# A change to a kernel

A Trainium2 kernel in raw Bass. Each change is traced through the code before it is run; then its result is given, and at the end why.

## The inputs

From the reference program:

~~~python
D_MODEL = 1024
BATCH = 1
SEQ = 256
DEPTH = 2
N_MEM = 256
EPS = 1e-6
NEG = -1e30
NSA_HEAD_DIM = 64
NSA_HEADS = (D_MODEL // 2) // NSA_HEAD_DIM
NSA_KV_GROUPS = 2
NSA_Q_WIDTH = NSA_HEADS * NSA_HEAD_DIM
NSA_KV_WIDTH = NSA_KV_GROUPS * NSA_HEAD_DIM
L_CMP = 32
D_CMP = 16
CMP_HIDDEN = 2 * NSA_HEAD_DIM
L_SLC = 64
N_SLC_SEL = 16
WINDOW = 512
Q_BLOCK = 128
FORCE_BONUS = 1.0e3
SGU_WIDTH = D_MODEL // 4
SGU_GROUPS = 4
SGU_CHUNK = 128
POOL_WIDTH = D_MODEL // 4
POOL_WINDOWS = (2, 4, 8, 16)
N_BRANCH = 3
IN_SPLITS = (NSA_Q_WIDTH, 6 * NSA_KV_WIDTH, 3 * NSA_HEADS, 2 * SGU_WIDTH, POOL_WIDTH, N_BRANCH * D_MODEL)
IN_WIDTH = NSA_Q_WIDTH + 6 * NSA_KV_WIDTH + 3 * NSA_HEADS + 2 * SGU_WIDTH + POOL_WIDTH + N_BRANCH * D_MODEL
XA_HEADS = 4
XA_HEAD_DIM = 128
XA_WIDTH = XA_HEADS * XA_HEAD_DIM
PEER_HEADS = 8
PEER_KEYS = 128
PEER_EXPERTS = PEER_KEYS * PEER_KEYS
PEER_QDIM = 128
PEER_TOPK = 16
PEER_BLOCK = 128
kernel_name = "hybrid_nsa_sgu_pool_peer_block"
~~~

The reference program's inputs, by name, type and shape:

~~~text
x: float32 [1, 256, 1024]
mem: float32 [1, 256, 1024]
mix_norm: float32 [2, 1024]
w_in: float32 [2, 1024, 5144]
nsa_q_norm: float32 [2, 64]
nsa_k_norm: float32 [2, 3, 64]
cmp_pe: float32 [2, 2, 32, 64]
cmp_w1: float32 [2, 2, 32, 64, 128]
cmp_w2: float32 [2, 2, 128, 64]
sgu_ln_g: float32 [2, 256]
sgu_ln_b: float32 [2, 256]
sgu_w: float32 [2, 4, 128, 128]
sgu_b: float32 [2, 4, 128]
pool_w: float32 [2, 4, 64, 64]
pool_scale: float32 [2, 256]
lift_a: float32 [2, 512, 1024]
lift_b: float32 [2, 256, 1024]
lift_c: float32 [2, 256, 1024]
w_out: float32 [2, 1024, 1024]
xa_norm: float32 [2, 1024]
mem_norm: float32 [2, 1024]
xa_wq: float32 [2, 1024, 512]
xa_wk: float32 [2, 1024, 512]
xa_wv: float32 [2, 1024, 512]
xa_q_norm: float32 [2, 128]
xa_k_norm: float32 [2, 128]
xa_wo: float32 [2, 512, 1024]
ffn_norm: float32 [2, 1024]
peer_wq: float32 [2, 1024, 1024]
peer_keys1: float32 [2, 128, 64]
peer_keys2: float32 [2, 128, 64]
peer_u: float32 [2, 16384, 1024]
peer_v: float32 [2, 16384, 1024]
~~~

## The kernel

This version passes the check below. Parts that the changes do not touch are left out, as marked.

~~~python
from contextlib import ExitStack
import numpy as np
import concourse.bass as bass
from concourse import mybir
F32 = mybir.dt.float32
F32R = mybir.dt.float32r
BF16 = mybir.dt.bfloat16
U32 = mybir.dt.uint32
ALU = mybir.AluOpType
ACT = mybir.ActivationFunctionType
AX = mybir.AxisListType
P = 128
DEPTH, D, S, MEM = 2, 1024, 256, 256
EPS, NEG = 1e-6, -1e30
HEADS, DK, KVG = 8, 64, 2
PAIRS = HEADS // 2
L_CMP, D_CMP, CMP_HID = 32, 16, 128
N_CMP = (S - L_CMP) // D_CMP + 1
NP_ = 16
SGU_W, SGU_G, POOL_W = 256, 4, 256
# ... lines 21 to 23 left out
T = S // P
KD = D // P
COL = 512
# ... lines 27 to 49 left out
PARITY = {b: i % 2 for i, b in enumerate(BLOCKS)}
# ... lines 51 to 55 left out
UNITS = [(t, br, j) for t in range(T) for br in range(2) for j in range(PAIRS)]
# ... lines 57 to 85 left out
OWN = [("memx", T * D), ("xn", T * D), ("mk", T * 512), ("mv", T * 512), ("mkT", XH * MEM), ("zkv", T * 768),
       ("zp", T * POOL_W), ("gates", T * 3072), ("ng", T * 24), ("knd", T * 512), ("KV2", 4 * S), ("blk", 2 * 16 * 32),
# ... lines 88 to 90 left out
REUSE = {"zq": ("memx", 0), "sg": ("memx", 1024), "rawd": ("mk", 0), "dT": ("mk", 0), "o": ("knd", 0),
         "junk": ("kTm", 0), "merged": ("w1", 0), "xo": ("gates", 4096), "pq": ("gates", 0), "pqT": ("gates", 2048), "xring": ("gates", 0), "xpT": ("gates", 2048),
         "sring": ("KV2", 0), "pT": ("blk", 0), "yT": ("vn", 0), "vblk": ("lnrow", 0),
# ... lines 94 to 104 left out
class Signal:
    def __init__(self, sem, per, primed=0):
        self.sem, self.per, self.primed, self.sent = sem, per, primed, 0
    def value(self, layer, k):
        return layer * self.per + (k + self.primed)
def trunk(nc, x, mem, stream, cols, parb, parr, lnrow, zgw, consts, pm, tril, out):
    ctx = ExitStack()
    with ctx:
# ... lines 113 to 116 left out
        raw = sb("raw", [P, RAW, PER_CHUNK, COL])
        w_hi = sb("w_hi", [P, SLOTS, COL], F32R)
        w_lo = sb("w_lo", [P, SLOTS, COL], F32R)
# ... lines 120 to 136 left out
        def region(name, size, *dims):
            v = big[:, OFF[name]:OFF[name] + size]
            if not dims:
                return v
            names = "abcde"[:len(dims)]
            return v.rearrange(f"p ({' '.join(names)}) -> p {' '.join(names)}", **dict(zip(names[1:], dims[1:])))
        memx, xn, junk = (region(n, T * D, T, D) for n in ("memx", "xn", "junk"))
        mk, mv, zq, sg, ot, xo, tmp = (region(n, T * 512, T, 512) for n in ("mk", "mv", "zq", "sg", "o", "xo", "tmp"))
        mkT = region("mkT", XH * MEM, XH, MEM)
        zkv = region("zkv", T * 768, T, 6, 128)
        zp = region("zp", T * POOL_W, T, POOL_W)
        gates = region("gates", T * 3072, T, 3072)
# ... lines 149 to 155 stand in the diff
        pe = region("pe", 32, 2, 16)
        kTm = region("kTm", 2 * 4 * S, 2, KVG, 2, S)
        qT = region("qT", PAIRS * S, PAIRS, S)
        sring = region("sring", 1024, 2, 2, 256)
        pT = region("pT", 1024, 2, 4, 128)
        xring = region("xring", 2048, 4, 2, MEM)
        xsquare = region("xring", 1024, T, COL)
# ... lines 163 to 233 left out
        acc = ctx.enter_context(nc.psum_tensor("acc", [P, 4, COL], F32))
        aux = ctx.enter_context(nc.psum_tensor("aux", [P, 4, COL], F32))
# ... lines 236 to 248 left out
        PER = dict(
# ... lines 250 to 255 left out
            rawd_ready=1, qk_mean=1, qk_sqrt=1, knd_ready=1, qn_ready=1, blk_ready=1,
# ... lines 257 to 267 left out
        sig = {n: Signal(sem(n), per, PRIMED.get(n, 0)) for n, per in PER.items()}
# ... lines 269 to 281 left out
        def bank(name):
            return aux[:, turn[name][0], :]
        class Engine:
# ... lines 285 to 288 left out
            def wait(self, name, k=None):
                s = sig[name]
                self.e.wait_ge(s.sem, self.value(s, s.per if k is None else k))
            def wait_filled(self, use):
                b, j = turn[use]
                self.e.wait_ge(filled[b].sem, self.value(filled[b], j + 1))
# ... lines 295 to 306 left out
            def settle(self):
                self.e.sem_inc(settled, 1)
            def step(self, ins, name=None, drains=None, block=None):
                if drains is not None:
                    b, j = turn[drains]
                    ins.then_inc(drained[b].sem, 1)
                    drained[b].sent += 1
                    self.wait_drained(drains)
                elif block is not None:
                    s = sig[f"acc_free{BLOCKS.index(block) % 2}"]
                    ins.then_inc(s.sem, 1)
                    s.sent += 1
                    self.wait_block(block)
                elif name is not None:
                    s = sig[name]
                    ins.then_inc(s.sem, 1)
                    s.sent += 1
                    self.e.wait_ge(s.sem, self.value(s, s.sent))
                else:
                    self.n += 1
                    ins.then_inc(self.own, 1)
                    self.e.wait_ge(self.own, self.n)
# ... lines 329 to 333 left out
        def _(sp):
            sp.wait_ge(sig["mem_in"].sem, 32)
            sp.wait_ge(const_in, 16)
            with sp.Fori(0, DEPTH * CHUNKS // RAW) as i:
                for r in range(RAW):
                    sp.wait_ge(lo_ready, i * (RAW * PER_CHUNK) + (r + 1) * PER_CHUNK)
                    sp.dma_start(raw[:, r], stream[bass.ds(i * RAW + r, 1)].rearrange(
                        "o p (k c) -> p (o k) c", c=COL)).then_inc(chunk_in[r], 16)
            for r in range(SLOTS // PER_CHUNK):
                sp.wait_ge(lo_ready, DEPTH * PIECES + (r + 1) * PER_CHUNK)
                sp.dma_start(raw[:, r], stream[r:r + 1].rearrange("o p (k c) -> p (o k) c", c=COL)).then_inc(chunk_in[r], 16)
# ... lines 345 to 349 left out
        def _(pool):
            pool.sem_inc(lo_ready, HELD)
            with pool.Fori(0, DEPTH) as layer:
                for first, end in ((0, SHARED), (SHARED, PIECES)):
                    with pool.Fori(0, (end - first) // HELD) as i:
                        for k in range(HELD):
                            if first == SHARED and k == HELD - 1:
                                pool.wait_ge(lo_shared, layer * ((PIECES - SHARED) // HELD) + i + 1)
                                pool.wait_ge(lo_ready, layer * PIECES + i * HELD + (HELD + first + k))
                                pool.sem_inc(lo_ready, 1)
# ... lines 360 to 365 left out
        def _(act):
# ... lines 367 to 369 left out
            def memory_hi(a, i):
                a.wait_filled(f"mem_T{i}")
                src = bank(f"mem_T{i}").rearrange("p (k t) -> p k t", t=S)
                for k in range(2):
                    kt = 2 * i + k
                    a.step(nc.scalar.activation(h_hi[:, kt, :], src[:, k, :], ACT.Copy,
# ... lines 376 to 391 left out
            with act.Fori(0, DEPTH) as layer:
# ... lines 393 to 397 left out
                def hi(n, late=False):
                    for _ in range(n):
                        k = done[0]
                        hi_piece(k, layer * TURNS + (k // PER_TURN + 1) * 16, layer * PIECES + (k + 1))
                        done[0] += 1
                        for m in range(5):
                            if done[0] == LAST[f"z_m{m}"] + SLOTS:
                                due.append(m)
                                if not late:
                                    read_gates(due.pop())
                def read_gates(m):
                    b = f"z_m{m}"
                    a.wait_pieces(LAST[b])
                    for t in range(T):
                        a.step(nc.scalar.activation(gates[:, t, m * COL:(m + 1) * COL], acc[:, PARITY[b] * 2 + t, :],
                                                    ACT.Tanh, scale=0.5), block=b if t == T - 1 else None)
                def hi_T(name, k0, nk, gain=1.0):
                    a.wait_filled(name)
                    src = bank(name).rearrange("p (k t) -> p k t", t=S)
                    for k in range(nk):
                        scale = gain if isinstance(gain, float) else col[:, gain + k:gain + k + 1]
                        a.step(nc.scalar.activation(rows_of(name[:2], k0)[0][:, k0 + k, :], src[:, k, :], ACT.Copy,
                                                    scale=scale), "hi_T" if k == nk - 1 else None)
                def half_squares(n):
                    for t in range(T):
                        a.step(nc.scalar.activation(junk[:, t, 0:COL], X[:, t, n * COL:(n + 1) * COL], ACT.Square,
# ... lines 424 to 428 left out
                for t in range(T):
                    hi(1)
# ... lines 431 to 435 left out
                hi(2)
                root(factors, "x_mean", "x_sqrt", 1)
                params = sig["params"].sem
                for name, size, src in (("zgw", 256, zgw), ("w1", 4256, parb), ("sgw", 896, parr)):
                    act.dma_start(big[:, OFF[name]:OFF[name] + size],
                                  src[bass.ds(layer, 1)].rearrange("o p c -> p (o c)")).then_inc(params, 16)
                    hi(1)
                act.dma_start(lnr, lnrow[bass.ds(layer, 1)].broadcast_to((P, 512))).then_inc(params, 16)
                hi(1)
                act.dma_start(trl, tril).then_inc(params, 16)
                hi(1)
                act.dma_start(big[:, OFF["pm"]:OFF["pm"] + 1536], pm).then_inc(params, 16)
                hi(1)
                for i in range(2):
                    hi_T(f"mix_T{i}", 2 * i, 2, C_MIX + 2 * i)
                hi(3)
                a.wait_pieces(14)
                hi_T("mix_T2", 4, 2, C_MIX + 4)
                hi(2)
                a.wait_pieces(16)
# ... lines 456 to 463 stand in the diff
                           block="z_sgu" if t == T - 1 else None)
                a.wait_filled("zg_p")
                a.step(nc.scalar.activation(zg_parts, bank("zg_p")[:, 0:S], ACT.Copy), drains="zg_p")
                hi(2)
                root(mvr[:, :, 1], "ln_mean", "ln_sqrt")
                hi(4)
                a.wait_filled("hid_p")
                a.step(nc.scalar.activation(hid_parts, bank("hid_p")[:, 0:CMP_HID], ACT.Copy), drains="hid_p")
                a.wait_filled("hid")
                a.step(nc.scalar.activation(hidT[:, :, :, 0:N_CMP], bank("hid")[:, 0:64].rearrange(
                    "p (c g n) -> p c g n", c=2, g=2)[:, :, :, 0:N_CMP], ACT.Gelu_apprx_tanh), drains="hid")
                a.wait_filled("zg")
                a.step(nc.scalar.activation(ng, bank("zg")[:, 0:48].rearrange("p (t c) -> p t c", t=T), ACT.Tanh,
                                            scale=0.5),
                       drains="zg")
                hi(3)
                a.wait("kc_mean")
                a.step(nc.scalar.activation(ssk[0:32], ssk[0:32], ACT.Sqrt), "kc_sqrt")
                hi(7, True)
                for u, (t, br, j) in enumerate(UNITS):
                    w = P * (t + 1)
                    a.wait("s_ready", u + 1)
                    for h in range(2):
                        a.step(nc.scalar.activation(sring[:, u % 2, h, 0:w], sring[:, u % 2, h, 0:w], ACT.Exp,
                                                    bias=nmx[:, u % 2, h:h + 1],
                                                    accum_out=sums[:, (t * 2 + br) % 2, 2 * j + h:2 * j + h + 1]),
                               "p_exp" if h == 1 else None)
                    if due:
# ... lines 492 to 498 left out
                    hi(2, u < len(UNITS) - 1)
# ... lines 500 to 502 left out
                hi(2)
                for i in range(2):
                    hi_T(f"br_T{i}", 2 * i, 2, 0.5)
                hi(10)
                for n in range(2):
                    for i in (2 * n, 2 * n + 1):
                        hi_T(f"mg_T{i}", 2 * i, 2, 0.5)
                    hi((8, 10)[n])
                for n in range(2):
                    for i in (2 * n, 2 * n + 1):
                        hi_T(f"xa_T{i}", 2 * i, 2, C_XA + 2 * i)
                    if n == 1:
                        hi(2)
                    a.wait_block(f"out{n}")
                    half_squares(n)
                    hi((3, 2)[n])
                root(ssx, "x_mean", "x_sqrt", 2)
                hi(3)
# ... lines 521 to 526 left out
                for t in range(T):
                    a.wait_filled(f"xq_T{t}")
                    a.step(nc.scalar.activation(xqT[:, :, t * P:(t + 1) * P], bank(f"xq_T{t}").rearrange("p (h s) -> p h s", h=XH),
                                                ACT.Copy, scale=col[:, C_XQN:C_XQN + 1]), drains=f"xq_T{t}")
                root(ssh[:, 0:8], "xq_mean", "xq_sqrt")
                a.step(nc.scalar.activation(st[:, 96:97], ident[:, 0:1], ACT.Exp))
                for u, (t, j) in enumerate(XUNITS):
                    a.wait("xs_ready", u + 1)
                    for h in range(2):
                        a.step(nc.scalar.activation(xring[:, u, h, :], bank(f"xs{u}")[:, h * MEM:(h + 1) * MEM],
                                                    ACT.Exp, scale=ssh[:, 4 * t + 2 * j + h:4 * t + 2 * j + h + 1], bias=xmx[:, u, h:h + 1],
                                                    accum_out=sums[:, t, 2 * j + h:2 * j + h + 1]),
                               **(dict(drains=f"xs{u}") if h else {}))
                for i in range(2):
                    hi_T(f"xo_T{i}", 2 * i, 2)
                hi(6)
                for n in range(2):
                    for i in (2 * n, 2 * n + 1):
                        hi_T(f"fu_T{i}", 2 * i, 2, C_FFN + 2 * i)
                    if n == 1:
                        hi(2)
                    a.wait_block(f"xo{n}")
                    half_squares(n)
                    hi((3, 2)[n])
                root(ssx, "x_mean", "x_sqrt", 3)
                hi(3)
                for i in range(2):
                    hi_T(f"ff_T{i}", 2 * i, 2, C_FFN + 2 * i)
                hi(6)
                a.wait_pieces(LAST["pq1"] - 2)
                hi_T("ff_T2", 4, 2, C_FFN + 4)
                hi(2)
# ... lines 559 to 561 left out
                def key_rows(i, key):
                    at = slice(key, key + 1) if isinstance(i, int) else bass.ds(i * 4 + key, 1)
                    return experts[:, at, :].rearrange("p o t -> p (o t)")
                def key_out(i, key):
                    if key < HALF:
                        act.wait_ge(used, layer * PIECES + i * 8 + (PROJ + SLOTS + 2 * (key + 1)))
                        rows = acc[:, (key + 2) % 4, 0:S]
                    else:
                        act.wait_ge(sig["u_sum"].sem, layer * (KEYS - HALF) + i * 4 + (key + 1 - HALF))
                        rows = key_rows(i, key)
                    nc.scalar.activation(key_rows(i, key), rows, ACT.Gelu_apprx_tanh).then_inc(sig["u_out"].sem, 1)
# ... lines 573 to 576 left out
                for k0, k1 in ((0, EXP_AT), (EXP_AT, HALF), (HALF, KEYS)):
                    if k0 < HALF:
                        a.step(nc.scalar.activation(tblw, tblw, ACT.Gelu_apprx_tanh))
                    if k0 == 0:
                        hi(2)
# ... lines 582 to 602 left out
                for end in (HALF, LOAD_AT) + tuple(k + 2 for k in MEM_AT) + (KEYS,):
# ... lines 604 to 614 left out
                    while key < end:
                        hi(1)
                        key_hi(0, key)
                        hi(1)
# ... lines 619 to 632 left out
                hi(SLOTS)
# ... lines 634 to 636 left out
        def _(pe_):
            pe_.sem_inc(used, SLOTS)
            pe_.wait_ge(const_in, 16)
            def memory_T(e, i):
# ... lines 641 to 647 left out
                filled[b].sent += 1
# ... lines 649 to 652 left out
            with pe_.Fori(0, DEPTH) as layer:
# ... lines 654 to 656 left out
                def fill(ins, use):
                    b, _ = turn[use]
                    ins.then_inc(filled[b].sem, 1)
                    filled[b].sent += 1
                def transposes(use, sources, waited=False):
                    if not waited:
                        e.wait_bank_free(use)
                    at = 0
                    for src in sources:
                        rows = src.shape[0]
                        ins = pe_.transpose(bank(use)[:, at:at + rows], src, ident[0:rows, 0:rows])
                        at += rows
                    fill(ins, use)
                def rows_T(uses, src, k0=0):
                    for i, use in enumerate(uses):
                        transposes(use, [src[:, t, k * P:(k + 1) * P] for k in (k0 + 2 * i, k0 + 2 * i + 1)
                                         for t in range(T)])
                piece_block = [(b, k, pieces_of(b)) for b, k in ORDER]
                def rows_there(tag, kt):
                    if (tag, kt // 2) not in waited:
                        waited.add((tag, kt // 2))
                        if (tag, kt) == ("br", 6):
# ... lines 679 to 681 left out
                def take(n):
                    for _ in range(n):
                        b, k, depth = piece_block[done[0]]
                        if k == 0:
                            i = BLOCKS.index(b)
                            s = sig[f"acc_free{i % 2}"]
                            pe_.wait_ge(s.sem, s.value(layer, i // 2))
                        pe_.wait_ge(lo_ready, layer * PIECES + (HELD + done[0] + 1))
                        slot = done[0] % SLOTS
                        tag, first = ROWS.get(b.rstrip("01"), ("mix", 0))
                        kt = first + k
                        rows_there(tag, kt)
                        r_hi, r_lo = rows_of(tag, kt)
                        for t in range(T):
                            dst = acc[:, PARITY[b] * 2 + t, :]
                            ts = slice(t * P, (t + 1) * P)
                            pe_.matmul(dst, r_hi[:, kt, ts], w_hi[:, slot, :], start=(k == 0), stop=False)
                            pe_.matmul(dst, r_hi[:, kt, ts], w_lo[:, slot, :], start=False, stop=False)
                            ins = pe_.matmul(dst, r_lo[:, kt, ts], w_hi[:, slot, :], start=False, stop=(k == depth - 1))
                        ins.then_inc(used, 1)
                        done[0] += 1
                for n in range(T):
                    e.wait("layer_free", n - 1)
                    take((8, 3)[n])
                e.wait("xn_ready", 1)
                rows_T([f"mix_T{i}" for i in range(4)], xn)
                take(21)
# ... lines 709 to 715 stand in the diff
                    for part in range(2):
                        for j in range(4):
                            k = 4 * r + j
                            ins = pe_.matmul(bank("zg_p")[32 * j:32 * j + 32, 0:S], zgr[:, k, :],
# ... lines 720 to 732 stand in the diff
                take(3)
                e.wait("blk_ready")
                e.wait_bank_free("hid_p")
                for r in range(L_CMP // 4):
                    for j in range(4):
                        c, lp = j // 2, (j % 2) * (L_CMP // 4) + r
                        ins = pe_.matmul(bank("hid_p")[32 * j:32 * j + 32, 0:CMP_HID], blk[:, c, lp, :, :].rearrange("p g n -> p (g n)"),
                                         w1[:, c, lp, :], start=(r == 0), stop=(r == L_CMP // 4 - 1))
                fill(ins, "hid_p")
                for t in range(T):
                    use = f"pool_d{t}"
                    e.wait_bank_free(use)
                    for m in range(2):
                        for c in range(t + 1):
                            for half in range(2):
                                g = 2 * m + half
                                ins = pe_.matmul(bank(use)[half * DK:(half + 1) * DK, m * P:(m + 1) * P],
                                                 zp[:, t - c, g * DK:(g + 1) * DK], pmx[:, 2 if c else t, g, :],
                                                 start=(c == 0), stop=(c == t))
                    fill(ins, use)
                e.wait_drained("hid_p")
                e.wait_bank_free("hid")
                fill(pe_.matmul(bank("hid")[:, 0:64], hid_parts, fold, start=True, stop=True), "hid")
                e.wait_drained("zg_p")
                e.wait_bank_free("zg")
                for t in range(T):
# ... lines 759 to 765 stand in the diff
                                start=True, stop=True), "cmp_k")
# ... lines 767 to 773 stand in the diff
                for g in range(SGU_G):
                    cs = slice(g * 64, (g + 1) * 64)
                    ins = pe_.matmul(bank("mixed").rearrange("p (t c) -> p t c", t=T)[:, :, cs], sgw[:, g, :], vn[:, :, cs],
                                     start=True, stop=True)
                fill(ins, "mixed")
                e.wait_drained("pool_d1")
                e.wait_bank_free("pool_y")
                for m in range(2):
                    ins = pe_.matmul(bank("pool_y")[:, m * S:(m + 1) * S], pw[:, m, :], dT[:, m, :], start=True, stop=True)
                fill(ins, "pool_y")
                take(2)
                e.wait("kcd_ready")
# ... lines 786 to 792 stand in the diff
                    e.wait_bank_free(f"s{u}")
                    fill(pe_.matmul(bank(f"s{u}")[:, 0:2 * w], qT[:, j, t * P:(t + 1) * P], kTm[:, br, j // 2, :, 0:w],
                                    start=True, stop=True), f"s{u}")
                e.wait_drained("q_T1")
                e.wait_drained("kn_T1")
                scores(0)
                scores(1)
# ... lines 800 to 807 left out
                for u, (t, br, j) in enumerate(UNITS):
                    if u == len(UNITS) - 1:
                        rows_T(["br_T2"], ob)
                    take(1)
# ... lines 812 to 815 left out
                    take(1)
# ... lines 817 to 820 left out
                    for h in range(2):
                        for c in range(t + 1):
                            at = (2 * j + h) * DK
                            g = j // 2
                            ins = pe_.matmul(bank(use)[:, at:at + DK], pT[:, u % 2, h * (t + 1) + c, :],
                                             zkv[:, c, 3 + 2 * br, g * DK:(g + 1) * DK], start=(c == 0), stop=(c == t))
# ... lines 827 to 836 left out
                take(2)
                e.wait("o_ready")
                rows_T(["br_T0", "br_T1"], ot)
                take(10)
                for n in range(2):
                    e.wait("merged_ready", n + 1)
                    rows_T([f"mg_T{i}" for i in (2 * n, 2 * n + 1)], merged, 4 * n)
                    take((8, 10)[n])
                for n in range(2):
                    e.wait_block(f"out{n}")
                    rows_T([f"xa_T{i}" for i in (2 * n, 2 * n + 1)], X, 4 * n)
                    take((4, 6)[n])
# ... lines 849 to 939 left out
                for t in range(T):
                    if t:
                        first_keys(3, 1)
                    for i in range(2):
                        for f in range(2):
                            e.wait_bank_free(f"ps{t}_{2 * i + f}")
# ... lines 946 to 1016 left out
        def _(dve):
            V = nc.vector
            dve.wait_ge(const_in, 16)
            for n, v in PRIMED.items():
                if n != "layer_free":
                    dve.sem_inc(sig[n].sem, v)
            for d in drained:
                dve.sem_inc(d.sem, 1)
            dve.sem_inc(sig["layer_free"].sem, PRIMED["layer_free"])
            def memory_lo(d, i):
                d.wait("mem_hi", i + 1)
                src = bank(f"mem_T{i}").rearrange("p (k t) -> p k t", t=S)
                for k in range(2):
                    kt = 2 * i + k
                    ins = V.scalar_tensor_tensor(out=h_lo[:, kt, :], in0=src[:, k, :], scalar=col[:, C_MEM + kt:C_MEM + kt + 1],
                                                 in1=h_hi[:, kt, :].bitcast(F32), op0=ALU.mult, op1=ALU.subtract)
                    if k:
                        d.step(ins, drains=f"mem_T{i}")
# ... lines 1035 to 1041 left out
            first.step(V.tensor_reduce(msq, xn, AX.X, ALU.add))
            first.step(V.tensor_scalar(msq, msq, 1.0 / D, EPS, ALU.mult, ALU.add))
# ... lines 1044 to 1046 left out
            with dve.Fori(0, DEPTH) as layer:
# ... lines 1048 to 1051 left out
                def lo_T(name, k0, nk, gain=1.0, src=None):
# ... lines 1053 to 1055 left out
                    if src is None:
                        src = bank(name).rearrange("p (k t) -> p k t", t=S)
                    for k in range(nk):
                        dst, hi = r_lo[:, k0 + k, :], r_hi[:, k0 + k, :].bitcast(F32)
                        g = gain if isinstance(gain, float) else col[:, gain + k:gain + k + 1]
                        ins = stt(dst, src[:, k, :], g, hi, ALU.mult, ALU.subtract)
                        if k < nk - 1:
                            d.step(ins)
                        elif name in turn:
                            d.step(ins, drains=name)
                        else:
                            d.step(ins, name)
                def mean(v, n, name):
                    d.step(V.tensor_scalar(v, v, 1.0 / n, EPS, ALU.mult, ALU.add), name)
                def rows_norm(v, src, dst, name):
                    for t in range(T):
                        d.step(V.tensor_scalar(dst[:, t, :], src[:, t, :], v[:, t:t + 1], None, ALU.mult),
                               name if t == T - 1 else None)
                def read_block(b, dsts, scale=None):
                    d.wait_pieces(LAST[b])
                    n = len(dsts)
                    for i, (t, c0, c1, dst) in enumerate(dsts):
                        src = acc[:, PARITY[b] * 2 + t, c0:c1]
                        ins = V.tensor_copy(dst, src) if scale is None else \
                            V.tensor_scalar(dst, src, scale[:, t:t + 1], None, ALU.mult)
                        d.step(ins, block=b if i == n - 1 else None)
# ... lines 1082 to 1087 left out
                for br in range(2):
                    for h in range(2):
                        d.step(V.memset(kTm[(1 - h) * DK:(2 - h) * DK, br, :, h, :], 0.0))
                halves = ident.rearrange("p (c a n) -> p c a n", c=2, a=2)
                d.step(V.tensor_tensor(fold.rearrange("p (c n) -> p c n", c=2), halves[:, :, 0, :], halves[:, :, 1, :], ALU.add))
# ... lines 1093 to 1095 left out
                d.step(V.memset(blk, 0.0))
                read_block("mem_k", [(t, 0, COL, mk[:, t, :]) for t in range(T)], ssm)
# ... lines 1098 to 1102 left out
                d.step(V.tensor_reduce(ssh[:, 0:8], tmph, AX.X, ALU.add))
# ... lines 1104 to 1106 left out
                read_block("mem_v", [(t, 0, COL, mv[:, t, :]) for t in range(T)], ssm)
                d.wait("mk_sqrt")
                d.step(V.reciprocal(ssh[:, 0:8], ssh[:, 0:8]))
                d.step(V.tensor_tensor(mkh, mkh, ssh[:, 0:8].unsqueeze(2).broadcast_to((P, 8, XD)), ALU.mult), "mk_n")
                d.wait("params")
                d.step(V.tensor_tensor(sgw, sgw, trl.unsqueeze(1).broadcast_to((P, SGU_G, P)), ALU.mult), "sgw_ready")
                zkf = zkv.rearrange("p t c d -> p t (c d)")
                read_block("z_q", [(t, 0, COL, zq[:, t, :]) for t in range(T)])
                read_block("z_kv0", [(t, 0, COL, zkf[:, t, 0:COL]) for t in range(T)])
                for i in range(2):
# ... lines 1117 to 1124 stand in the diff
                zqh = zq.rearrange("p t (h c) -> p (t h) c", c=DK)
                tq = tmp.rearrange("p t (h c) -> p (t h) c", c=DK)
# ... lines 1127 to 1138 stand in the diff
                    for br in range(2):
                        r = ssh[:, 16 + 4 * br + 2 * t:18 + 4 * br + 2 * t].unsqueeze(2).unsqueeze(3).broadcast_to((P, 2, 2, DK))
                        src = zkv[:, t, 2 + 2 * br, :].rearrange("p (g c) -> p g c", g=2).unsqueeze(2).broadcast_to((P, 2, 2, DK))
                        d.step(V.tensor_tensor(knd[:, t, br], src, r, ALU.mult), "knd_ready" if t and br else None)
                d.step(V.tensor_tensor(zqh, zqh, ssh[:, 0:16].unsqueeze(2).broadcast_to((P, 16, DK)), ALU.mult), "qn_ready")
                d.wait_block("z_sgu")
                for t in range(T):
# ... lines 1146 to 1165 stand in the diff
                    v = bank(use).rearrange("p (g s) -> p g s", g=2)
                    for h in range(2):
                        ps = slice(h * DK, (h + 1) * DK)
                        ins = V.tensor_scalar(kTm[ps, br, :, h, :], v[ps], col[ps, C_KN + 1 + br:C_KN + 2 + br], None, ALU.mult)
                        if h:
                            d.step(ins, drains=use)
                        else:
                            d.step(ins)
                for i in range(2):
                    use = f"q_T{i}"
                    d.wait_filled(use)
                    d.step(V.tensor_scalar(qT[:, 2 * i:2 * i + 2, :], bank(use).rearrange("p (j s) -> p j s", j=2),
                                           col[:, C_QN:C_QN + 1], None, ALU.mult), drains=use)
                d.wait("ln_sqrt")
                d.step(V.reciprocal(mvr[:, :, 1], mvr[:, :, 1]))
                for t in range(T):
# ... lines 1182 to 1184 left out
                    d.step(V.tensor_tensor(vn[:, t, :], vn[:, t, :], lnr[:, 256:512], ALU.add), "vn_ready" if t else None)
                d.wait_drained("hid")
                d.step(V.tensor_copy(hid_rep[:, :, :, 0:N_CMP],
                                     hidT[:, 1, :, 0:N_CMP].unsqueeze(2).broadcast_to((P, 2, 4, N_CMP))), "hidrep")
                for t in range(T):
                    use = f"pool_d{t}"
                    d.wait_filled(use)
                    d.step(V.tensor_copy(dT[:, :, t * P:(t + 1) * P], bank(use)[:, 0:S].rearrange("p (m s) -> p m s", m=2)),
                           drains=use)
                d.wait_filled("cmp_k")
                d.step(V.tensor_copy(kcs[0:32], bank("cmp_k")[0:32, 0:DK]), drains="cmp_k")
                d.step(V.tensor_tensor(kcq[0:32], kcs[0:32], kcs[0:32], ALU.mult))
                d.step(V.tensor_reduce(ssk[0:32], kcq[0:32], AX.X, ALU.add))
                mean(ssk[0:32], DK, "kc_mean")
                d.wait_filled("cmp_v")
                d.step(V.tensor_tensor(vblk.rearrange("p (h c) -> p h c", h=8),
                                       bank("cmp_v")[:, 0:DK].unsqueeze(1).broadcast_to((P, 8, DK)),
                                       bmask.unsqueeze(2).broadcast_to((P, 8, DK)), ALU.mult), drains="cmp_v")
                d.wait("kc_sqrt")
                d.step(V.reciprocal(ssk[0:32], ssk[0:32]))
                d.step(V.tensor_scalar(kcd[0:32], kcs[0:32].unsqueeze(1).broadcast_to((32, 2, DK)), ssk[0:32], None, ALU.mult),
                       "kcd_ready")
                d.wait_filled("mixed")
                for t in range(T):
                    for g in range(SGU_G):
                        cs = slice(g * 64, (g + 1) * 64)
                        at = t * SGU_W + g * 64
                        ins = stt(ob[:, t, cs], bank("mixed")[:, at:at + 64], col[:, C_SB + g:C_SB + g + 1], sg[:, t, cs],
                                  ALU.add, ALU.mult)
                        if t == T - 1 and g == SGU_G - 1:
                            d.step(ins, drains="mixed")
                        else:
                            d.step(ins)
                sig["ob_ready"].sent += 1
                dve.sem_inc(sig["ob_ready"].sem, 1)
                d.wait_filled("pool_y")
                for m in range(2):
                    ins = V.tensor_scalar(yT[:, m, :], bank("pool_y")[:, m * S:(m + 1) * S],
                                          col[:, C_PSC + m:C_PSC + m + 1], None, ALU.mult)
                    if m:
                        d.step(ins, drains="pool_y")
# ... lines 1226 to 1229 left out
                for h in range(2):
                    ps = slice(h * DK, (h + 1) * DK)
                    ins = V.tensor_scalar(KcB[ps, :, h, 0:N_CMP], kct[ps, :, 0:N_CMP], col[ps, C_KN:C_KN + 1], None, ALU.mult)
                    if h:
                        d.step(ins, drains="kc_T")
                    else:
                        d.step(ins)
                def unit_scores(u):
                    t, br, j = UNITS[u]
                    w = P * (t + 1)
                    use = f"s{u}"
                    mask = (cmask[:, P:2 * P] if t == 0 else cmask).unsqueeze(1).broadcast_to((P, 2, w))
                    d.wait_filled(use)
                    d.step(stt(sring[:, u % 2, :, 0:w], bank(use)[:, 0:2 * w].rearrange("p (h s) -> p h s", h=2), DK ** -0.5,
                               mask, ALU.mult, ALU.add), drains=use)
# ... lines 1245 to 1247 left out
                for t in range(T):
                    ins = stt(sc[:, t], bank("cmp_s")[:, t * P:(t + 1) * P].rearrange("p (h n) -> p h n", h=8), DK ** -0.5,
                              cneg[:, t, :].unsqueeze(1).broadcast_to((P, 8, 16)), ALU.mult, ALU.add)
                    if t:
                        d.step(ins, drains="cmp_s")
# ... lines 1253 to 1255 left out
                cmb = cmx.unsqueeze(2).broadcast_to((P, 16, 16))
                d.step(V.tensor_reduce(cmx, scf, AX.X, ALU.max))
                d.step(V.tensor_tensor(scf, scf, cmb, ALU.subtract), "cs_ready")
                def combine(use, t, k, weights, first, done=None):
                    d.step(V.reciprocal(coef, weights))
                    d.step(stt(coef, ng[:, t, k:24:3], 1.0, coef, ALU.add, ALU.mult))
                    d.wait_filled(use)
                    dst = (ot if first else tmp)[:, t, :].rearrange("p (h c) -> p h c", h=8)
                    d.step(V.tensor_tensor(dst, bank(use).rearrange("p (h c) -> p h c", h=8),
                                           coef.unsqueeze(2).broadcast_to((P, 8, DK)), ALU.mult), drains=use)
# ... lines 1266 to 1269 left out
                for u, (t, br, j) in enumerate(UNITS):
# ... lines 1271 to 1273 left out
                    d.step(V.tensor_copy(pT[:, u % 2, 0:n, :], bank(use)[:, 0:n * P].rearrange("p (n s) -> p n s", n=n)), drains=use)
# ... lines 1275 to 1281 left out
                    if u == 1:
                        d.wait_filled("pc_T")
                        d.step(V.tensor_copy(pcT, bank("pc_T")[:, 0:256].rearrange("p (t s) -> p t s", t=2)), drains="pc_T")
# ... lines 1285 to 1352 left out
                def x_probs(u):
                    use = f"xp_T{u}"
                    d.wait_filled(use)
                    d.step(V.tensor_copy(xpT[:, u], bank(use).rearrange("p (n s) -> p n s", n=4)), drains=use)
# ... lines 1357 to 1362 left out
                for t in range(T):
# ... lines 1364 to 1366 left out
                    d.step(V.tensor_tensor(xo[:, t, :].rearrange("p (h c) -> p h c", h=4),
                                           bank(f"xo_{t}").rearrange("p (h c) -> p h c", h=4),
                                           coef[:, 0:4].unsqueeze(2).broadcast_to((P, 4, XD)), ALU.mult),
                           drains=f"xo_{t}")
                    sig["xo_ready"].sent += 1
                    dve.sem_inc(sig["xo_ready"].sem, 1)
# ... lines 1373 to 1380 left out
                for i in range(4):
                    use = f"pq_T{i}"
                    d.wait_filled(use)
                    d.step(V.tensor_copy(pqT[:, 2 * i:2 * i + 2, :], bank(use).rearrange("p (j s) -> p j s", j=2)), drains=use)
                d.step(V.tensor_copy(ranks, iota16.unsqueeze(1).unsqueeze(3).broadcast_to((P, 2, TOPK, PH))))
                for t in range(T):
                    for i in range(4):
                        use = f"ps{t}_{i}"
                        d.wait_filled(use)
                        d.step(V.tensor_copy(rs[t][:, 4 * (i // 2):4 * (i // 2) + 4, i % 2, :],
                                             bank(use).rearrange("p (h k) -> p h k", h=4)), drains=use)
# ... lines 1392 to 1440 left out
                d.step(V.tensor_copy(slot_b, slot_cols[:, 1]), drains="slot_T0")
                d.wait_filled("slot_T1")
                rest = bank("slot_T1")[:, 0:S]
                for c in range(PARTS):
                    ins = V.tensor_copy(slot_parts[:, :, c, :], rest.unsqueeze(2).broadcast_to((P, S, 2)))
                    if c == PARTS - 1:
                        d.step(ins, drains="slot_T1")
# ... lines 1448 to 1484 left out
                def key_sum(i, key):
                    dve.wait_ge(used, layer * PIECES + i * 8 + (PROJ + SLOTS + 2 * (key + 1)))
                    at = slice(key, key + 1) if isinstance(i, int) else bass.ds(i * 4 + key, 1)
                    V.tensor_reduce(experts[:, at, :].rearrange("p o t -> p (o t)"),
                                    acc[:, (key + 2) % 4, :].rearrange("p (n s) -> p s n", n=2),
                                    AX.X, ALU.add).then_inc(sig["u_sum"].sem, 1)
                def weighted(i, q):
                    src = experts[:, bass.ds(i * 4 + q, 1), :].rearrange("p o t -> p (o t)")
# ... lines 1493 to 1566 left out
        for s in filled + drained:
            assert s.sent == s.per, ([f.sent for f in filled], [f.sent for f in drained], n_uses)
# ... lines 1569 to 1651 left out
~~~

## The check

Each version is built for the chip and then run in the instruction-level simulator with its race detector on. The run must end, and the outputs must be finite and agree with the reference within bounds. A version can fail by a data race, a semaphore race, a deadlock, NaN or inf, wrong values, a read of memory that it has not written, or a refusal by the build. The simulator fills memory that was never written with NaN and refuses most reads of bytes that still belong to an earlier tile.

## Change 1, to the kernel above

~~~diff
--- before.py
+++ after.py
@@ -149,7 +149,6 @@
         ng = region("ng", T * 24, T, 24)
         rawd = region("rawd", T * 512, T, 4, 2, DK)
         knd = region("knd", T * 512, T, 2, KVG, 2, DK)
-        KV2 = region("KV2", 4 * S, 4, S)
         blk = region("blk", 1024, 2, 16, 2, 16)
         w1 = region("w1", 4096, 2, 16, 128)
         w2 = region("w2", 128, 2, DK)
@@ -456,8 +455,9 @@
                 hi_T("mix_T3", 6, 2, C_MIX + 6)
                 hi(4)
                 root(ssh[:, 0:8], "mk_mean", "mk_sqrt")
-                hi(29)
+                hi(24)
                 root(ssh, "qk_mean", "qk_sqrt")
+                hi(5)
                 a.wait_pieces(LAST["z_sgu"])
                 for t in range(T):
                     a.step(nc.scalar.activation(sg[:, t, :], acc[:, PARITY["z_sgu"] * 2 + t, :], ACT.Gelu_apprx_tanh),
@@ -709,7 +709,11 @@
                 e.wait("mk_n")
                 for i in range(2):
                     transposes(f"mk_T{i}", [mk[:, t, h * XD:(h + 1) * XD] for h in (2 * i, 2 * i + 1) for t in range(T)])
-                take(16)
+                take(8)
+                e.wait("rawd_ready")
+                for i in range(2):
+                    transposes(f"raw_T{i}", [rawd[:, t, cg, :, :] for cg in (2 * i, 2 * i + 1) for t in range(T)])
+                take(8)
                 e.wait("params")
                 e.wait_bank_free("zg_p")
                 for r in range(KD // 4):
@@ -720,13 +724,9 @@
                                              rows_of("mix", k)[part][:, k, :].bitcast(F32), start=(r == 0 and part == 0),
                                              stop=(r == KD // 4 - 1 and part == 1))
                 fill(ins, "zg_p")
-                e.wait("rawd_ready")
-                for i in range(2):
-                    transposes(f"raw_T{i}", [rawd[:, t, cg, :, :] for cg in (2 * i, 2 * i + 1) for t in range(T)])
                 e.wait("knd_ready")
                 for br in range(2):
                     transposes(f"kn_T{br}", [knd[:, t, br, g, :, :] for g in range(KVG) for t in range(T)])
-                take(3)
                 e.wait("qn_ready")
                 for i in range(2):
                     transposes(f"q_T{i}", [zq[:, t, j * P:(j + 1) * P] for j in (2 * i, 2 * i + 1) for t in range(T)])
@@ -759,7 +759,7 @@
                     ins = pe_.matmul(bank("zg")[:, t * 24:(t + 1) * 24], zg_parts[:, t * P:(t + 1) * P], zg_fold,
                                      start=True, stop=True)
                 fill(ins, "zg")
-                take(3)
+                take(4)
                 e.wait_drained("hid")
                 e.wait_bank_free("cmp_k")
                 fill(pe_.matmul(bank("cmp_k")[0:32, 0:DK], hidT[:, 0, :, :], w2[:, 0, :],
@@ -767,7 +767,7 @@
                 e.wait("hidrep")
                 e.wait_bank_free("cmp_v")
                 fill(pe_.matmul(bank("cmp_v")[:, 0:DK], hid_rep, w2[:, 1, :], start=True, stop=True), "cmp_v")
-                take(3)
+                take(4)
                 e.wait("sgw_ready")
                 e.wait("vn_ready")
                 e.wait_bank_free("mixed")
@@ -786,7 +786,7 @@
                 e.wait_bank_free("kc_T")
                 e.settle()
                 transposes("kc_T", [kcd[0:32]], waited=True)
-                take(2)
+                take(3)
                 def scores(u):
                     t, br, j = UNITS[u]
                     w = P * (t + 1)
@@ -1117,8 +1117,6 @@
                     d.wait_filled(f"mk_T{i}")
                     d.step(V.tensor_scalar(mkT[:, 2 * i:2 * i + 2, :], bank(f"mk_T{i}").rearrange("p (h m) -> p h m", h=2),
                                            col[:, C_XKN:C_XKN + 1], None, ALU.mult), drains=f"mk_T{i}")
-                read_block("z_kv1", [(t, 0, 256, zkf[:, t, COL:768]) for t in range(T)]
-                           + [(t, 256, COL, zp[:, t, :]) for t in range(T)])
                 for t in range(T):
                     src = zkv[:, t, 0:2, :].rearrange("p c (g d) -> p (c g) d", g=2).unsqueeze(2).broadcast_to((P, 4, 2, DK))
                     d.step(V.tensor_copy(rawd[:, t], src), "rawd_ready" if t else None)
@@ -1127,12 +1125,32 @@
                 d.step(V.tensor_tensor(tq, zqh, zqh, ALU.mult))
                 d.step(V.tensor_reduce(ssh[:, 0:16], tq, AX.X, ALU.add))
                 for br in range(2):
+                    if br:
+                        read_block("z_kv1", [(t, 0, 256, zkf[:, t, COL:768]) for t in range(T)]
+                                   + [(t, 256, COL, zp[:, t, :]) for t in range(T)])
                     kk = zkv[:, :, 2 + 2 * br, :].rearrange("p t (g c) -> p t g c", g=2)
                     tk = tmp[:, 0, 0:256].rearrange("p (t g c) -> p t g c", t=2, g=2)
                     d.step(V.tensor_tensor(tk, kk, kk, ALU.mult))
                     d.step(V.tensor_reduce(ssh[:, 16 + 4 * br:20 + 4 * br].rearrange("p (t g) -> p t g", t=2), tk,
                                            AX.X, ALU.add))
                 mean(ssh, DK, "qk_mean")
+                for c in range(2):
+                    use = f"raw_T{c}"
+                    d.wait_filled(use)
+                    rows = bank(use).rearrange("p (g n l r) -> p g l n r", g=KVG, l=8, r=2)
+                    for lh in range(2):
+                        for r in range(2):
+                            ps = slice(r * DK, (r + 1) * DK)
+                            lp = slice(8 * lh, 8 * lh + 8)
+                            ins = V.tensor_tensor(blk[ps, c, lp, :, 0:N_CMP].rearrange("p l g n -> p g l n"),
+                                                  rows[ps, :, :, lh:lh + N_CMP, r],
+                                                  pe[ps, c, lp].unsqueeze(1).unsqueeze(3).broadcast_to((DK, KVG, 8, N_CMP)), ALU.add)
+                            if lh and r:
+                                d.step(ins, drains=use)
+                            else:
+                                d.step(ins)
+                sig["blk_ready"].sent += 1
+                dve.sem_inc(sig["blk_ready"].sem, 1)
                 d.wait("qk_sqrt")
                 d.step(V.reciprocal(ssh, ssh))
                 for t in range(T):
@@ -1146,20 +1164,6 @@
                     d.step(V.bn_stats(bns[:, t, :], sg[:, t, SGU_W:2 * SGU_W]))
                     d.step(V.bn_aggr(mvr[:, t, :], bns[:, t, :]))
                 d.step(V.tensor_scalar(mvr[:, :, 1], mvr[:, :, 1], 1.0, EPS, ALU.mult, ALU.add), "ln_mean")
-                for i in range(2):
-                    use = f"raw_T{i}"
-                    d.wait_filled(use)
-                    v = bank(use).rearrange("p (c s) -> p c s", c=2)
-                    d.step(V.tensor_copy(KV2[0:DK, 2 * i:2 * i + 2, :], v[0:DK]))
-                    d.step(V.tensor_copy(KV2[DK:P, 2 * i:2 * i + 2, 0:S - 1], v[DK:P, :, 1:S]), drains=use)
-                k2 = KV2.rearrange("p c (n l r) -> p l c n r", l=8, r=2)
-                for c in range(2):
-                    for lh in range(2):
-                        for g in range(KVG):
-                            src = k2[:, :, 2 * c + g, lh:lh + N_CMP, 0]
-                            add = pe[:, c, 8 * lh:8 * lh + 8].unsqueeze(2).broadcast_to((P, 8, N_CMP))
-                            d.step(V.tensor_tensor(blk[:, c, 8 * lh:8 * lh + 8, g, 0:N_CMP], src, add, ALU.add),
-                                   "blk_ready" if c and lh and g else None)
                 for br in range(2):
                     use = f"kn_T{br}"
                     d.wait_filled(use)
~~~

### Trace

1. Hunks in the diff's order.
   - The KV2 view goes; its columns stay under `sring`.
   - ACT: `hi(29)` becomes `hi(24)`, root of `ssh`, `hi(5)`.
   - PE: `take(16)` becomes `take(8)`, the raw_T0/raw_T1 transposes, `take(8)`.
   - PE: the raw_T block after zg_p goes, and so does the `take(3)` before `e.wait("qn_ready")`.
   - PE: the takes after zg, after cmp_v and after kc_T become 4, 4, 3 (from 3, 3, 2).
   - DVE: the z_kv1 read moves between the two `br` sums of squares.
   - DVE: blk is built straight from PSUM banks raw_T0/raw_T1, before `d.wait("qk_sqrt")`; blk_ready becomes a sem_inc.
   - DVE: the old KV2/blk block goes.

2. Does rawd read anything not yet written? z_kv0 writes `zkf[:, t, 0:COL]`, which is 512 columns, components 0 to 3 of 128. rawd reads components 0:2. For br=0, `kk` reads component 2; for br=1 it reads component 4, which z_kv1 writes just before. rawd overlays mk; both `wait_filled("mk_T{i}")` precede its writes, so the PE reads of mk have ended. Closed.

3. Does the new blk hold the old values? Bank raw_T{c} has 512 columns: g (2) by 256 tokens, and 256 = 16·8·2. The old code shifted the upper half by one token and read offset 16n+2l; the new code reads r=1 on partitions 64 to 127, token 16n+2l+1. These agree. Shapes are out (64,2,8,15), in0 (64,2,8,15), and pe broadcast to (64,2,8,15). The largest n is lh+15=16, inside 16. Each operand has three free dims, like the kept knd multiply, whose source is (g, broadcast, c). There is one PSUM input and one SBUF input, and the Trainium skill allows VectorE one PSUM tensor input. Column n=15 keeps the zero from `V.memset(blk, 0.0)`. pe arrives with parb, under the earlier `d.wait("params")`. Closed.

4. Does blk_ready count once, after all writes? `step` waits for each instruction's own increment, and the last (lh=1, r=1) drains and waits. `dve.sem_inc` follows, adding 1 with `blk_ready=1`. raw_T0 and raw_T1 are each drained once. Closed.

5. Do the PE totals agree? Old from mk_T: 16+3+3+3+3+2=30. New: 8+8+3+4+4+3=30. ACT: 29=24+5. Totals match, so what remains is where the pieces fall between the waits.

6. How far may ACT run ahead? `hi_piece(k, ..., layer * PIECES + (k + 1))` carries the bound on `used`; PE primes `used` with SLOTS, and each piece taken adds 1. Piece k overwrites slot k % SLOTS, so it needs taken ≥ k+1−SLOTS. Where does `done` start? Its initial line is left out. SP, after all DEPTH·CHUNKS chunks, loads SLOTS further pieces, and each layer ends with `hi(SLOTS)`, so ACT enters a layer SLOTS pieces ahead. Check with mix_T0: ACT has called hi 2+2+3+1+1+1=10 times before `hi_T("mix_T0"...)`, while PE takes 8+3=11 before those transposes, so a start at 0 could not have worked. With a start at SLOTS, the n-th hi of a layer needs taken ≥ n.

7. That rule against the passing code. ACT's n: 10, then 13, 15, 19 before the mk root, 48 before the qk root, 50 after zg_p, 54 before hid_p. PE's taken: 11, 32 after take(21), 48 before rawd, 51 before qn_ready, 54 before hid_p. n=48 meets 48 and n=54 meets 54 exactly. `hi(7, True)` ends at n=64, a block end, which suits its `late` flag. Lines 424 to 435 are partly left out; any extra hi there would raise n and tighten the count, as 48 already allows none.

8. The new code up to the qk root. ACT needs n=43. PE takes to 40, waits for rawd_ready (DVE, from z_kv0, no dependence on the qk root), fills raw_T0/1, and continues to 48. Available pieces are SLOTS plus the hi count, so PE and ACT feed each other here. qk_mean needs z_kv1, which with blocks in the natural order ends at piece 40. ACT then runs its root and `hi(5)`, n=48, against taken 48. No cycle.

9. From z_sgu on. ACT reads z_sgu, waits for zg_p and drains it. `hi(2)` needs taken 50. PE after zg_p: knd_ready, kn_T, qn_ready, q_T, then the single remaining `take(3)`, giving 51. DVE posts knd_ready and qn_ready after the qk root, and raw_T0/1 are drained before that. 51 ≥ 50, so it passes. The ln root needs ln_mean, which DVE posts after z_sgu. It also passes.

10. Next comes ACT's `hi(4)`, n=51 to 54, in front of
    `a.wait_filled("hid_p")` and the step with `drains="hid_p"`.
    n=52 needs taken ≥ 52. Where can PE be? At 51 it does `e.wait("blk_ready")`, the hid_p matmuls, pool_d0 and pool_d1, then `e.wait_drained("hid_p")`. The next take is `take(4)`, after the zg fill, behind that wait. The only drain of hid_p is ACT's, which stands after `hi(4)`. So PE waits for ACT's hid_p drain while ACT waits for piece 52 to be taken. In the old order two `take(3)` lines stood before `e.wait("blk_ready")`, giving 54, which released `hi(4)`. The change moved three pieces behind the wait and left `hi(4)` where it was.

11. Could something else raise `used` or drain hid_p? `used` counts `ins.then_inc(used, 1)` in take, in program order on PE, and hid_p drains only on the printed ACT step. The lines from the `take(3)` to `wait_drained("hid_p")` are all printed and hold no other take. Slack would exist only if ACT entered the layer at least three pieces short of SLOTS, which step 6 and the exact meeting of 48 and 54 speak against.

12. Remaining places. After zg PE would reach 55, then 59 behind hidrep, and ACT's `hi(3)` needs 57; DVE posts hidrep without that hi, so no cycle arises there. raw_T before zg_p changes issue order; the bank table is left out, and a rotation over four banks would put them on different banks.

13. Weighing: data, shapes and blk values hold. The cycle in step 10 does not depend on timing: PE stops at 51 pieces in front of hid_p's drain and ACT stops in `hi(4)` needing 52. It would arise in the first layer, before any output. The one reservation is the unprinted start of `done`. The forecast is a hang.

Verdict before the run: it deadlocks (chance of passing: 13 in 100).

### Result

The version deadlocked.

~~~text
DeadlockException: Deadlock detected!
simulate(): machine quiescent with 7 timeline(s) still parked — deadlock:
  Core 0: ACT waits for PE, PE waits for ACT.
  The program has branches, so an instruction said to be still to come may never run.
  Core 0: ACT is stuck at I-668 (Activation, kernel.py:384): used (Sem107) is 55 and must be >= 56. PE I-3035 (Matmult, kernel.py:700) adds 1 on each pass of its loop, and PE is stuck in that loop at I-3681; 255 more instructions would add to it.
  Core 0: PE is stuck at I-3681 (RegisterAlu, just before kernel.py:755): aux3_drained (Sem170) is 4 and must be >= 5. ACT I-684 (Activation, kernel.py:471) would add 1, but comes 7 instructions after I-668, where ACT is stuck; 20 more instructions would add to it.
  Core 0: DVE is stuck at I-7253 (TensorCopy, kernel.py:1191): aux2_drained (Sem169) is 5 and must be >= 6. ACT I-642 (Activation, kernel.py:466) adds 1 on each pass of its loop, and ACT is stuck in that loop at I-668; 36 more instructions would add to it.
  Core 0: PL is stuck at I-169 (EventSemaphore, just before kernel.py:362): hi_ready (Sem104) is 55 and must be >= 56. ACT I-288 (Activation, kernel.py:384) adds 1 on each pass of its loop, and ACT is stuck in that loop at I-668; 279 more instructions would add to it.
  Core 0: SP is stuck at I-9480 (FusedRegOps, just before kernel.py:339): lo_ready (Sem105) is 63 and must be >= 64. PL I-135 (TensorTensor, kernel.py:362) adds 1 on each pass of its loop, and PL is stuck in that loop at I-169; 15 more instructions would add to it.
~~~

## Trying a fix

Step 10 found this cycle. `used` at 55 is the priming plus 51 takes, and the required 56 is piece 52, inside ACT's `hi(4)`. PE's `aux3_drained` wait, 4 against 5, is for hid_p. ACT must drain hid_p before asking for pieces 52 to 54.

~~~diff
--- before.py
+++ after.py
@@ -467,5 +467,5 @@
                 hi(2)
                 root(mvr[:, :, 1], "ln_mean", "ln_sqrt")
-                hi(4)
+                hi(1)
                 a.wait_filled("hid_p")
                 a.step(nc.scalar.activation(hid_parts, bank("hid_p")[:, 0:CMP_HID], ACT.Copy), drains="hid_p")
@@ -477,5 +477,5 @@
                                             scale=0.5),
                        drains="zg")
-                hi(3)
+                hi(6)
                 a.wait("kc_mean")
                 a.step(nc.scalar.activation(ssk[0:32], ssk[0:32], ACT.Sqrt), "kc_sqrt")
~~~

ACT now needs only 51 takes before draining hid_p, exactly what PE has made. PE then fills zg and takes 55, reaches 59 behind hidrep, and `hi(6)` needs 57. ACT's total stays unchanged, and the PE schedule of the change stays whole. PE's 55th piece uses the last one prepared before `hi(6)`. A left-out wait around shared pieces, or a later fault hidden by the hang, remains the main risk. Chance of passing: 86 in 100.

The patched version passed the check.

The run confirms that ACT and PE now get past each other in both layers; it does not prove either hunk alone, and the patched version was not run on a chip. The patch cures the fault and gives up ACT preparing three pieces ahead of the hid_p drain. "ACT must drain hid_p before asking for pieces 52 to 54" is too strong: PE taking those pieces before its wait would also break the cycle.

## Why change 1 failed

The rule comes from the code: a wait must not stand before an increment that the awaited engine needs before it can release that wait. The original kernel kept it with two `take(3)` lines before `e.wait("blk_ready")`; change 1 kept only one. Such waits cannot be satisfied on a chip either; the Trainium skill's page on debugging hangs lists unsatisfiable semaphore waits as a cause.

The trace in hindsight. The forecast was right, and step 10 decided it. Step 5 is false in "Old from mk_T: 16+3+3+3+3+2=30" and "New: 8+8+3+4+4+3=30": both leave out the unchanged `take(2)` before `e.wait("kcd_ready")`, so each total is 32; the equality stands. Steps 6, 7 and 11 rested on the unprinted start of `done`; the values 55 and 56 agree with a start of SLOTS, SLOTS being 4. Step 3 is false in "The largest n is lh+15=16": 16 is the end of the slice and the largest index is 15, so the read still stays inside. Step 8's block order and step 12's bank rotation were also guesses; ACT stopping in `hi(4)` shows that the waits of step 8 were passed, and the patched version passed with both left as they were.

To carry over. When a change moves piece takes past a wait on another engine's drain, recount the pieces taken before that wait against those the draining engine must see taken before it drains; equal totals do not show that the order is safe.
